# A change to a kernel

A Trainium2 kernel in raw Bass. Each change is traced through the code before it is run; then its result is given, and at the end why.

## The inputs

From the reference program:

~~~python
D_MODEL = 1024
BATCH = 1
SEQ = 128
DEPTH = 2
DEC_BATCH = 1
DEC_SEQ = 256
PAST_LEN = 128
GRID_W = 64
D_CONV = 512
CONV_WIDTH = 31
N_HEADS_B = 4
HEAD_DIM_B = 64
D_ATTN = N_HEADS_B * 2 * HEAD_DIM_B
D_IN_EVEN = 2 * D_CONV + 3 * D_ATTN
D_MIX_OUT = D_CONV + D_ATTN
N_FOURIER_GROUPS = 4
N_EXPERT_GROUPS = 4
EXPERTS_PER_GROUP = 4
N_EXPERTS = N_EXPERT_GROUPS * EXPERTS_PER_GROUP
TOP_K_IN_GROUP = 2
D_EXPERT = 512
ROPE_BASE = 10000.0
Q_BLOCK = 128
N_ATTN_LAYERS = (DEPTH + 1) // 2
N_FOURIER_LAYERS = DEPTH // 2
EPS = 1e-6
kernel_name = 'hybrid_diffusion_conv_diffattn_fnet_hmoe_step'
~~~

The reference program's inputs, by name, type and shape:

~~~text
x_prompt: float32 [1, 128, 1024]
x_sample: float32 [1, 256, 1024]
cache_k: float32 [1, 1, 128, 4, 128]
cache_v: float32 [1, 1, 128, 4, 128]
c: float32 [1, 1024]
c_ctx: float32 [1024]
w_mod: float32 [2, 1024, 6144]
b_mod: float32 [2, 6144]
norm1_g: float32 [2, 1024]
norm2_g: float32 [2, 1024]
w_in_even: float32 [1, 1024, 2560]
conv_w: float32 [1, 31, 512]
conv_b: float32 [1, 512]
conv_ln_g: float32 [1, 512]
conv_ln_b: float32 [1, 512]
lambda_q1: float32 [1, 64]
lambda_k1: float32 [1, 64]
lambda_q2: float32 [1, 64]
lambda_k2: float32 [1, 64]
subln_g: float32 [1, 128]
w_out_even: float32 [1, 1024, 1024]
w_fnet: float32 [1, 1024, 1024]
w_router_group: float32 [2, 1024, 4]
b_router_group: float32 [2, 4]
w_router_expert: float32 [2, 1024, 16]
b_router_expert: float32 [2, 16]
w_gate_exp: float32 [2, 16, 1024, 512]
w_up_exp: float32 [2, 16, 1024, 512]
w_down_exp: float32 [2, 16, 512, 1024]
final_norm_g: float32 [1024]
~~~

## The kernel

This version passes the check below. Parts that the changes do not touch are left out, as marked.

~~~python
import numpy as np
import concourse.bass as bass
from concourse import mybir
from contextlib import ExitStack
D = 1024
TOK = 384
TB = 3
NE = 16
SLOTS = 2 * TOK
F = 512
UNIT = 2048
RAW, SPL = 6, 3
# ... lines 13 to 18 left out
BIG = 100000.0
CAP = 96
GROUPS = 3
# ... lines 22 to 42 left out
C_ID, C_TRI, C_ONE = 0, 128, 256
# ... lines 44 to 48 left out
C_SC = 636
# ... lines 50 to 56 stand in the diff
    c = np.zeros((128, C_ALL), np.float32)
# ... lines 58 to 64 left out
        for half, pos in enumerate((j // 64, j % 64)):
# ... lines 66 to 71 left out
    for b in range(4):
        c[:, C_EP + 17 * b:C_EP + 17 * b + 16] = (CAP * b + p)[:, None]
        c[:, C_EP + 17 * b + 16] = BIG
        c[:, C_P + b] = p + CAP * b
# ... lines 76 to 81 stand in the diff
        c[:, C_SEL + i] = p % 32 == i
# ... lines 83 to 98 left out
def build(nc, x_prompt, x_sample, cache_k, cache_v, c, c_ctx, w_mod, b_mod, norm1_g, norm2_g, w_in_even,
# ... lines 100 to 103 left out
    f32, f32r, i32 = mybir.dt.float32, mybir.dt.float32r, mybir.dt.int32
    ACT, ALU, AX = mybir.ActivationFunctionType, mybir.AluOpType, mybir.AxisListType
    ds = bass.ds
    ctx = ExitStack()
    with ctx:
        def sem(name):
            return ctx.enter_context(nc.semaphore(name))
        at = [16512]
        def place(name, words, dt=f32, shape=None, over=None):
            off = over if over is not None else at[0]
            if over is None:
                at[0] += -(-4 * words // 32) * 32
            return nc.alloc_sbuf_tensor_at(name, [128] + list(shape or [words]), dt, offset=off)
# ... lines 117 to 123 left out
        o_th, o_tl = at[0], at[0] + 12 * D
# ... lines 125 to 134 left out
        par = place("par", 6 * D, f32, [3, 2, D])
        mrt = place("mrt", 768, f32, [3, 256], over=o_par + 16 * D)
        bz = place("bz", 1024, f32, [4, 256], over=o_par + 20 * D)
# ... lines 138 to 143 left out
        o_s = at[0]
# ... lines 145 to 151 left out
        xg = place("xg", 1024, over=o_s)
        xg1 = place("xg1", 1024, over=o_h)
        sg = place("sg", 512, over=o_s + 4096)
        hid = place("hid", 512, over=o_s + 6144)
        yrow = place("yrow", 1024, over=o_s + 8192)
        yT = place("yT", 3 * D, f32, [8, TOK], over=o_s + 4096)
        lgT = place("lgT", TOK, over=o_s + 16896)
# ... lines 159 to 165 stand in the diff
        hTo = place("hTo", 512, f32, [4, 128], over=o_s + 16384)
        P = place("P", 3072, f32, [2, 2, 768], over=o_s)
        dftt = place("dftt", 2304, over=o_s + 12288)
        assert o_s + 12288 + 9216 <= end_s
        cst = place("cst", C_N)
# ... lines 171 to 188 left out
        lams = place("lams", 8)
        sub = place("sub", 128)
        wr = place("wr", 160, f32, [8, 20])
        brt = place("brt", 40, f32, [2, 20])
# ... lines 193 to 198 stand in the diff
        mxi = place("mxi", 8, i32)
        assert at[0] <= 229344, at[0]
        ps = ctx.enter_context(nc.psum_tensor("ps", [128, 8, 512], f32))
        ident = cst[:, C_ID:C_ID + 128]
        modd = nc.dram_tensor("modd", [4, 2, 3, D], f32).ap()
        def quads(t, row):
            return t[row::32, :]
        modx = nc.dram_tensor("modx", [3, 2, 3 * D], f32).ap()
# ... lines 207 to 218 stand in the diff
        s_hf, s_hfa, s_mh, s_ml = sem("first_h"), sem("first_h_act"), sem("first_hi"), sem("first_lo")
        s_gate, s_plain, s_pev = sem("gates_in"), sem("plain_used"), sem("plain_evac")
        s_mxs, s_mset, s_mdone = [sem(f"products_stored{i}") for i in range(2)], sem("set_in"), sem("set_done")
        s_sq, s_rstd, s_h = sem("sq_sum"), sem("rstd"), sem("h_ready")
# ... lines 223 to 233 stand in the diff
        s_yo, s_y = sem("proj_added"), sem("y_ready")
# ... lines 235 to 242 left out
        s_xsc, s_xtp, s_xT = sem("x_scattered"), sem("x_picked"), sem("x_T")
        s_xg = [sem(f"x_gathered{i}") for i in range(2)]
        s_sg, s_hid, s_hT = sem("silu_gate"), sem("hidden"), sem("hid_T")
# ... lines 246 to 251 stand in the diff
        s_dch, s_pch, s_ach = sem("dve_chain"), sem("pool_chain"), sem("act_chain")
        OV = [{n: sem(f"ov{l}_{n}") for n in ("g", "i", "u", "tp", "xt", "sg", "hid", "htp", "ht", "y", "st")}
# ... lines 254 to 257 left out
        hid_ps = ps[:, 2:5, 0:256].rearrange("p s (g n) -> p s g n", g=2)
# ... lines 259 to 264 stand in the diff
        block = ctx.enter_context(nc.Block())
        @block.sync
        def _(sp):
# ... lines 268 to 281 left out
            def load(r, src, k=None):
                if r >= RAW:
                    sp.wait_ge(*freed(r - RAW))
                dst = raw[:, r % RAW, :]
# ... lines 286 to 296 left out
            def overflow_loads(l):
                O = OV[l]
# ... lines 299 to 355 left out
        def hold(pool, signal, value):
            pool.wait_ge(signal, value)
            pool.sem_inc(s_hold, 1)
        def overflow_pool(pool, l):
            O = OV[l]
            pool.wait_ge(s_mx, l + 1)
            cnt = pool.value_load(mxi[0:1, 0:1], min_val=0, max_val=TOK)
            with pool.If(cnt > CAP):
                for b in (1, 2, 3):
                    with pool.Fori(0, NE) as e:
                        n0 = NE * (b - 1)
                        hold(pool, O["i"], e + (17 * (b - 1) + 1))
                        pool.indirect_dma_start(
                            out=xg[0:CAP, :], out_offset=None, in_=xs,
                            in_offset=bass.IndirectOffsetOnAxis(ap=gix[0:CAP, 0:1], axis=0),
                            bounds_check=SLOTS - 1, oob_is_err=False).then_inc(O["g"], 16)
# ... lines 372 to 379 stand in the diff
            def link(ins):
                n[0] += 1
                ins.then_inc(s_pch, 1)
                pool.wait_ge(s_pch, n[0])
# ... lines 384 to 391 stand in the diff
                for c in range(3):
                    pool.dma_start(quads(bz[:, c, :], i), b_mod[0, D * c:D * c + D].rearrange("(j n) -> j n", j=4)).then_inc(s_bmod, 16)
                pool.dma_start(quads(bz[:, 3, :], i), norm1_g[0].rearrange("(j n) -> j n", j=4)).then_inc(s_bmod, 16)
            nc.gpsimd.memset(zpad[:], 0.0).then_inc(s_zp, 1)
            def load_par(m):
                for cond in range(2):
                    pool.dma_start(par[:, 0:2, cond, :], modd[m, cond, 0:2, :].partition_broadcast(128)).then_inc(s_par, 16)
            def load_gate(m):
                pool.dma_start(par[:, 2, :, :], modd[m, :, 2, :].partition_broadcast(128)).then_inc(s_gate, 16)
# ... lines 401 to 420 left out
            for l in range(2):
# ... lines 422 to 424 left out
                if l == 0:
                    pool.wait_ge(s_plain, 7)
                    for i, v in enumerate((lambda_q1, lambda_k1, lambda_q2, lambda_k2)):
                        pool.dma_start(lamv[:, i, :], v[0].partition_broadcast(128)).then_inc(s_yin, 16)
                    pool.dma_start(lnb[:, 0, :], conv_ln_g[0].partition_broadcast(128)).then_inc(s_yin, 16)
                    pool.dma_start(lnb[:, 1, :], conv_ln_b[0].partition_broadcast(128)).then_inc(s_yin, 16)
                    pool.dma_start(sub[:], subln_g[0].partition_broadcast(128)).then_inc(s_yin, 16)
                    for m in range(2):
                        pool.dma_start(brt[:, m, 0:4], b_router_group[m].partition_broadcast(128)).then_inc(s_yin, 16)
                        pool.dma_start(brt[:, m, 4:20], b_router_expert[m].partition_broadcast(128)).then_inc(s_yin, 16)
                    pool.wait_ge(s_h, 3)
                    pool.dma_start(ck[:], cache_k[0, 0].rearrange("s h e -> s (h e)")).then_inc(s_cach, 16)
                    pool.dma_start(cv[:], cache_v[0, 0].rearrange("s h e -> s (h e)")).then_inc(s_cach, 16)
                    def taps(t0, t1):
                        for tap in range(t0, t1):
                            pool.wait_ge(s_prod, tap + 1)
                            if tap > 1:
# ... lines 442 to 498 left out
                def gather(e):
                    for s in range(GROUPS):
                        pool.indirect_dma_start(
                            out=xg3[e % 2][:, s, :], out_offset=None, in_=xs4,
                            in_offset=bass.IndirectOffsetOnAxis(ap=stab[:, 16 * s + e:16 * s + e + 1], axis=0),
                            bounds_check=4 * SLOTS - 1, oob_is_err=False).then_inc(s_xg[e % 2], 16)
                def scatter(e):
                    pool.wait_ge(s_yev, NE * l + e + 1)
                    for s in range(GROUPS):
                        pool.indirect_dma_start(
                            out=ysl4, out_offset=bass.IndirectOffsetOnAxis(ap=stab[:, 16 * s + e:16 * s + e + 1], axis=0),
                            in_=yrow3[:, s, :], in_offset=None, bounds_check=4 * SLOTS - 1, oob_is_err=False).then_inc(s_ysc, 16)
                pool.wait_ge(s_zp, l + 2)
                pool.wait_ge(s_mx, l + 1)
                pool.wait_ge(s_xsc, 96 * (l + 1))
# ... lines 514 to 536 stand in the diff
                else:
                    pool.dma_start(par[:, 0, 0, :], final_norm_g.partition_broadcast(128)).then_inc(s_par, 16)
                if l == 0:
                    pool.wait_ge(s_gu, 1)
# ... lines 541 to 548 left out
        def _(pe):
            def mm(out, a, b, start, stop):
                return nc.tensor.matmul(out, a, b, start=start, stop=stop)
# ... lines 552 to 560 left out
            def plain(q, bank):
                r, kp = plain_ring(q), q % 4
                pe.wait_ge(s_raw[r % RAW], 16 * (r // RAW + 1))
                if q == 16:
                    pe.wait_ge(s_mrow, 3)
                if kp == 0 and q >= 20:
                    pe.wait_ge(s_pev, q // 4 - 4)
                w = raw[:, r % RAW, :].rearrange("p (k n) -> p k n", k=2)
                for k in range(2):
                    for j in range(4):
                        last = mm(ps[32 * j:32 * j + 32, bank, 0:256], cS[:, 2 * kp + k, :], w[:, k, 256 * j:256 * j + 256],
                                  kp + k == 0, kp + k == 4)
                last.then_inc(s_plain, 1)
# ... lines 574 to 583 left out
            def project(g0, l):
# ... lines 585 to 633 left out
                for t in range(TB):
                    last = mm(ps[:, 6, 20 * t:20 * t + 20], lgT[:, 128 * t:128 * t + 128], cst[:, C_SEL:C_SEL + 20], True, True)
                last.then_inc(s_lg, 1)
            pe.wait_ge(s_sil, 1)
            for q in range(4):
                plain(q, 6)
            pe.wait_ge(s_cst, 16)
# ... lines 641 to 651 stand in the diff
            for c in range(2):
# ... lines 653 to 657 left out
            for l in range(2):
                if l == 0:
# ... lines 660 to 687 left out
                    for q in range(8, 12):
                        plain(q, 7)
                    for i in range(4):
                        pe.wait_ge(s_qkv, i + 1)
                        qkv_unit(6 + i, 4 * (i % 2))
                    pe.wait_ge(s_qkv, 6)
                    pe.wait_ge(s_cach, 32)
                    srcs = [h[:, 0, 512:1024], h[:, 0, 0:512], ck[:, :], h[:, 1, 512:1024], h[:, 2, 512:1024],
                            h[:, 1, 0:512], h[:, 2, 0:512]]
                    for j, src in enumerate(srcs):
                        if j == 3:
# ... lines 699 to 794 left out
                tri, one = cst[:, C_TRI:C_TRI + 128], cst[:, C_ONE:C_ONE + 128]
                sel = rt[:, 320:368]
# ... lines 797 to 799 left out
                def count(n, i, by):
                    return n if i is None else i * (2 * by) + n
# ... lines 802 to 834 left out
                def expert(e, i=None):
                    pe.wait_ge(s_xT, count(NE * l + e + 1, i, 1))
                    if e or l:
                        pe.wait_ge(s_hid, count(NE * l + e, i, 1))
                    into_hidden(e, 0, i)
                    into_hidden(e, 1, i)
                    if e:
                        pe.wait_ge(s_hT, count(NE * l + e, i, 1))
                        if e > 1 or l:
                            pe.wait_ge(s_yev, count(NE * l + e - 1, i, 1))
                        out_of_hidden(e - 1, 0, i)
                        out_of_hidden(e - 1, 1, i)
# ... lines 847 to 858 left out
                O = OV[l]
                pe.wait_ge(s_mx, l + 1)
                cnt = pe.value_load(mxi[0:1, 0:1], min_val=0, max_val=TOK)
                with pe.If(cnt > CAP):
                    for b in (1, 2, 3):
                        with pe.Fori(0, NE) as e:
# ... lines 865 to 871 left out
                            for u in range(6):
                                if u == 4:
# ... lines 874 to 877 left out
                                    last.then_inc(O["htp"], 1)
                                    pe.wait_ge(O["ht"], e + (n0 + 1))
                                pe.wait_ge(O["w"][u % 2], e * 48 + 16 * (3 * n0 + u // 2 + 1))
                                if u < 4:
                                    w = wov[:, u % 2, :].rearrange("p (k n) -> p k n", k=4)
                                    for k in range(4):
                                        kk = 4 * (u % 2) + k
                                        last = mm(ps[0:CAP, 2 + u // 2, :], xTo[:, kk, 0:CAP], w[:, k, :], kk == 0, kk == 7)
                                else:
                                    w = wov[:, u % 2, :].rearrange("p (k n) -> p k n", k=2)
                                    for k in range(2):
                                        kk = 2 * (u - 4) + k
# ... lines 890 to 900 stand in the diff
            cnt = act.value_load(mxi[0:1, 0:1], min_val=0, max_val=TOK)
            with act.If(cnt > CAP):
                for b in (1, 2, 3):
                    with act.Fori(0, NE) as e:
                        n0 = NE * (b - 1)
                        act.wait_ge(O["tp"], e + (n0 + 1))
# ... lines 907 to 909 left out
                        last.then_inc(O["xt"], 1)
                        act.wait_ge(O["u"], e * 6 + (6 * n0 + 4))
                        nc.scalar.activation(sg[0:CAP, :], ps[0:CAP, 2, :], ACT.Silu).then_inc(O["sg"], 1)
                        act.wait_ge(O["htp"], e + (n0 + 1))
                        nc.scalar.activation(hTo[:, :, 0:CAP], ps[:, 4, :].rearrange("p (k n) -> p k n", k=4)[:, :, 0:CAP],
# ... lines 915 to 921 stand in the diff
                n = 16 * (ring(g) // RAW + 1)
                act.wait_ge(s_raw[ring(g) % RAW], n if i is None else i * 16 + n)
                if WF <= g < WF + SPL:
                    act.wait_ge(s_dn, 2 * NE)
                elif g >= SPL:
                    act.wait_ge(s_unit, g - SPL + 1 if i is None else i * 6 + (g - SPL + 1))
                nc.scalar.activation(H[:, g % SPL, :], raw[:, ring(g) % RAW, :], ACT.Copy).then_inc(s_hi, 1)
            def squares(added=None):
                for t in range(TB):
                    if added is not None:
                        act.wait_ge(s_gu, added + t + 1)
                    nc.scalar.activation(h[:, t, :], y[:, t, :], ACT.Square, accum_out=small[:, t:t + 1]).then_inc(s_sq, 1)
            def t_hi(r):
                for t in range(TB):
                    act.wait_ge(s_tp, 3 * r + t + 1)
                    for b in range(2):
                        nc.scalar.activation(hTh[:, 4 * b:4 * b + 4, 128 * t:128 * t + 128],
                                             ps[:, 2 * t + b, :].rearrange("p (k n) -> p k n", k=4), ACT.Copy).then_inc(s_th, 1)
            def f_hi(q):
                act.wait_ge(s_s2, q + 1)
                for oc in range(2):
                    nc.scalar.activation(hTh[:, 2 * q + oc, :], ps[:, 4 + 2 * (q % 2) + oc, 0:TOK], ACT.Copy).then_inc(s_fh, 1)
            act.dma_start(cT[:, 0, :], c_ctx.rearrange("(p k) -> p k", p=128)).then_inc(s_cT, 16)
            act.dma_start(cT[:, 1, :], c[0].rearrange("(p k) -> p k", p=128)).then_inc(s_cT, 16)
            act.dma_start(cst[:], consts[:, 0:C_N]).then_inc(s_cst, 16)
# ... lines 947 to 950 left out
            act.wait_ge(s_cz, 1)
# ... lines 952 to 958 stand in the diff
                if ci >= 2:
                    act.wait_ge(s_mxs[ci % 2], 32 * (ci // 2))
                nc.scalar.activation(mrow2[:, ci % 2, :], ps[:, bank, 0:256], ACT.Copy).then_inc(s_pev, 1)
                act.wait_ge(s_pev, ci + 1)
                for cond in range(2):
                    act.dma_start(modx[ci // 3, cond, D * (ci % 3):D * (ci % 3) + D].rearrange("(j n) -> j n", j=4),
                                  quads(mrow2[:, ci % 2, :], cond)).then_inc(s_mxs[ci % 2], 16)
            def count(n, i, by):
                return n if i is None else i * (2 * by) + n
            for l in range(2):
# ... lines 969 to 978 left out
                if l == 0:
# ... lines 980 to 997 left out
                    def sigmoid_out(j, b):
# ... lines 999 to 1001 left out
                        nc.scalar.activation(sig[:], ps[:, b:b + 2, 0:TOK], ACT.Sigmoid).then_inc(s_sig, 1)
                    def qkv_out(j, b, dst):
                        act.wait_ge(s_unit, WIN + j + 1)
                        nc.scalar.activation(dst, ps[:, b:b + 3, 0:256], ACT.Copy).then_inc(s_qkv, 1)
                    def products(t0, t1):
                        for tap in range(t0, t1):
                            src = zpad[:, 0, tap:tap + CL]
                            if tap:
                                if tap > 2:
# ... lines 1011 to 1017 stand in the diff
                    sigmoid_out(0, 6)
# ... lines 1019 to 1034 left out
                    qkv_out(7, 4, h[:, :, 768:1024])
# ... lines 1036 to 1042 stand in the diff
                        act.wait_ge(s_atp, j + 1)
                        nc.scalar.activation(dst, ps[:, j, :].rearrange("p (k n) -> p k n", k=4), ACT.Copy,
# ... lines 1045 to 1055 left out
                    for u in range(12):
# ... lines 1057 to 1071 left out
                        dst = cat[:, t, 512 + 128 * hd:640 + 128 * hd]
# ... lines 1073 to 1088 left out
                        chunk_out(j)
# ... lines 1090 to 1097 stand in the diff
                        act.wait_ge(s_s1, q + 1)
                        for jj in range(2):
                            nc.scalar.activation(
                                P[:, q % 2, jj, :].rearrange("p (s n) -> p s n", s=2)[:, :, 128:384],
                                ps[:, 2 * jj + 1, :].rearrange("p (s n) -> p s n", s=2), ACT.Copy).then_inc(s_Pa, 1)
# ... lines 1103 to 1109 left out
                nc.scalar.activation(lgT[:], ps[:, 7, 0:TOK], ACT.Copy).then_inc(s_lgc, 1)
                act.wait_ge(s_rg, 2 * l + 1)
                nc.scalar.activation(rt[:, 72:84], rt[:, 60:72], ACT.Exp).then_inc(s_re, 1)
                act.wait_ge(s_rg, 2 * l + 2)
                nc.scalar.activation(rt[:, 303:306], rt[:, 300:303], ACT.Exp).then_inc(s_re, 1)
                def silu_gate(e, i=None):
                    act.wait_ge(s_pair, count(2 * (NE * l + e + 1), i, 2))
                    if e or l:
                        act.wait_ge(s_hid, count(NE * l + e, i, 1))
# ... lines 1119 to 1127 stand in the diff
                        y_rows(e - 1, i)
                act.wait_ge(s_xtp, l + 1)
                for b in range(2):
                    last = nc.scalar.activation(
                        xT[:, 0, :, 128 * b:128 * b + 128].rearrange("p s (k n) -> p k s n", k=4),
# ... lines 1133 to 1139 stand in the diff
                    expert(3, i)
                expert(14)
                expert(15)
# ... lines 1143 to 1145 left out
            for t in range(TB):
                act.wait_ge(s_h, 12 + t + 1)
                dst = y_prompt[0] if t == 0 else y_sample[0, 128 * (t - 1):128 * t, :]
                act.dma_start(dst, h[:, t, :]).then_inc(s_out, 16)
            act.wait_ge(s_out, 48)
        def route(dve, link, l):
# ... lines 1152 to 1164 left out
            ml, d, oh1, sel, oh2, ml2, pos, t16 = (v(132, 16), v(180, 16), v(228, 16), v(320, 16), v(368, 16), v(416, 16),
                                                  v(464, 16), v(512, 16))
            m1, m2 = rt[:, 276:279], rt[:, 279:282]
            dm, r, w1, w2, rp = rt[:, 300:303], rt[:, 303:306], rt[:, 306:309], rt[:, 309:312], rt[:, 312:315]
            df, gt, mx = rt[:, 560:566], rt[:, 640:708], rt[:, 708:709]
# ... lines 1170 to 1191 left out
            V.tensor_tensor(sel, oh1, oh2, ALU.add).then_inc(s_sel, 1)
# ... lines 1193 to 1200 left out
            cnt, c01, tot, rank = v(512, 16), rt[:, 416:432], rt[:, 432:448], rt[:, 568:571].unsqueeze(2)
            link(V.tensor_copy(cnt, ps[:, 7, 48:96].rearrange("p (t w) -> p t w", t=3)))
            link(V.tensor_copy(pos, ps[:, 7, 0:48].rearrange("p (t w) -> p t w", t=3)))
            link(V.tensor_tensor(c01, cnt[:, 0, :], cnt[:, 1, :], ALU.add))
# ... lines 1205 to 1210 stand in the diff
            link(V.memset(rt[:, 592:640], 0.0))
            sums = [rt[:, 592:616], rt[:, 616:640]]
            link(V.tensor_tensor(tot, c01, cnt[:, 2, :], ALU.add))
            link(V.tensor_copy(sums[0][:, 8:24], tot))
            for i, k in enumerate((1, 2, 4, 8)):
                a, b = sums[i % 2], sums[1 - i % 2]
                link(V.tensor_tensor(b[:, 8:24], a[:, 8:24], a[:, 8 - k:24 - k], ALU.add))
            off = sums[1][:, 8:24]
# ... lines 1219 to 1223 left out
            V.tensor_copy(di[:, 0:6], df).then_inc(s_route, 1)
# ... lines 1225 to 1230 left out
            link(V.tensor_tensor(gtab[:, 0:68], gt, cst[:, C_EP:C_EP + 68], ALU.add))
            for s in range(GROUPS):
                link(V.tensor_scalar(gt[:, 0:16], tot, cst[:, C_ET + s:C_ET + s + 1], 4 * BIG, ALU.is_le, ALU.mult))
                link(V.tensor_scalar(gt[:, 16:32], off, 4.0, cst[:, C_ES + s:C_ES + s + 1], ALU.mult, ALU.add))
                link(V.tensor_tensor(stab[:, 16 * s:16 * s + 16], gt[:, 0:16], gt[:, 16:32], ALU.add))
# ... lines 1236 to 1241 stand in the diff
            def link(ins):
                n[0] += 1
                ins.then_inc(s_dch, 1)
                dve.wait_ge(s_dch, n[0])
            def rest(g, i=None):
                dve.wait_ge(s_hi, g + 1 if i is None else i * 6 + (g + 1))
                nc.vector.tensor_tensor(L[:, g % SPL, :], raw[:, ring(g) % RAW, :], H[:, g % SPL, :].bitcast(f32),
                                        ALU.subtract).then_inc(s_lo, 1)
            def count(n, i, by):
                return n if i is None else i * (2 * by) + n
# ... lines 1252 to 1289 left out
            def project(g0):
# ... lines 1291 to 1303 left out
                for j in range(4):
# ... lines 1305 to 1320 left out
                    if j == 0:
                        dve.wait_ge(s_cbp, l + 1)
                        nc.vector.tensor_tensor(cb[:], ps[:, 3, 64:104].rearrange("p (c w) -> p c w", c=2),
                                                brt[:, l, :].unsqueeze(1).to_broadcast([128, 2, 20]), ALU.add).then_inc(s_cb, 1)
                    if j == 3:
                        last.then_inc(s_hj, 1)
                        nc.vector.memset(rt[:, 719:720], 0.0).then_inc(s_y, 1)
# ... lines 1328 to 1333 stand in the diff
                    dve.wait_ge(s_rstd, 1)
                    for t in range(TB):
# ... lines 1336 to 1371 left out
                    def glu(i, b):
                        dve.wait_ge(s_unit, WIN + 2 * i + 2)
                        dve.wait_ge(s_sig, i + 1)
                        for t0, t1, o in ((0, 128, PAD), (128, 384, ZS)):
# ... lines 1376 to 1382 stand in the diff
                    rest(WIN + 4)
# ... lines 1384 to 1389 left out
                        taps(ALONE + 7 * i, ALONE + 7 * i + 7)
# ... lines 1391 to 1397 stand in the diff
                        nk = 128 if u < 4 else 384
                        dve.wait_ge(s_sc, u + 1)
                        b = 2 * (u % 2)
                        nc.vector.tensor_reduce(out=small[:, 64 + 2 * u:66 + 2 * u], in_=ps[:, b:b + 2, 0:nk], axis=AX.X,
# ... lines 1402 to 1469 left out
                def x_transposed(e, i=None):
                    dve.wait_ge(s_xT, count(NE * l + e, i, 1))
                    dve.wait_ge(s_xg[e % 2], count(48 * ((NE // 2 - 1 + e % 2) * l + (e + 1) // 2), i, 24))
                    if e > 1 or l:
                        dve.wait_ge(s_pair, count(2 * (NE * l + e - 1), i, 2))
                    nc.vector.transpose(xT[:, e % 2, :, :].rearrange("p s (k n) -> p s k n", k=8),
                                        xg3[e % 2].rearrange("p s (n k) -> p s k n", k=8)).then_inc(s_xT, 1)
                def hidden(e, i=None):
                    dve.wait_ge(s_sg, count(NE * l + e + 1, i, 1))
                    if e or l:
                        dve.wait_ge(s_hT, count(NE * l + e, i, 1))
                    nc.vector.tensor_tensor(hid3, hid_ps[:, :, 1, :], sg3, ALU.mult).then_inc(s_hid, 1)
                    dve.wait_ge(s_hid, count(NE * l + e + 1, i, 1))
                    if e > 1 or l:
                        dve.wait_ge(s_dn, count(2 * (NE * l + e - 1), i, 2))
                    nc.vector.transpose(hT[:, e % 2, :, :].rearrange("p s (k n) -> p s k n", k=4),
                                        hid3.rearrange("p s (n k) -> p s k n", k=4)).then_inc(s_hT, 1)
                def expert(e, i=None):
                    if e + 1 < NE:
                        x_transposed(e + 1, i)
# ... lines 1490 to 1500 stand in the diff
                    for b in (1, 2, 3):
                        if b > 1:
                            dve.wait_ge(O["i"], 17 * (b - 1))
                        nc.vector.tensor_copy(gix[:, 0:1], gtab[:, 17 * b:17 * b + 1]).then_inc(O["i"], 1)
                        with dve.Fori(0, NE) as e:
                            dve.wait_ge(O["sg"], e + (NE * (b - 1) + 1))
# ... lines 1507 to 1521 stand in the diff
            for t in range(TB):
                dve.wait_ge(s_rstd, 4 + t + 1)
                nc.vector.scalar_tensor_tensor(out=h[:, t, :], in0=y[:, t, :], scalar=small[:, 3 + t:4 + t],
                                               in1=par[:, 0, 0, :], op0=ALU.mult, op1=ALU.mult).then_inc(s_h, 1)
# ... lines 1526 to 1549 left out
~~~

## The check

Each version is built for the chip and then run in the instruction-level simulator with its race detector on. The run must end, and the outputs must be finite and agree with the reference within bounds. A version can fail by a data race, a semaphore race, a deadlock, NaN or inf, wrong values, a read of memory that it has not written, or a refusal by the build. The simulator fills memory that was never written with NaN and refuses most reads of bytes that still belong to an earlier tile.

## Change 1, to the kernel above

~~~diff
--- before.py
+++ after.py
@@ -50,7 +50,9 @@
 C_SEL = 637
 C_ES = 657
 C_ET = 660
-C_N = 663
+C_EU = 663
+C_N = 666
+LATE = 2
 C_ALL = C_N + 128
 W_IN_ORDER = (2, 0, 3, 1, 4, 5, 6, 7, 8, 9)
 def constants():
@@ -76,6 +78,7 @@
     for s in range(GROUPS):
         c[:, C_ES + s] = 4 * (32 * s + p % 32) + p // 32
         c[:, C_ET + s] = 32 * s + p % 32
+        c[:, C_EU + s] = 32 * s + p % 32 + 1
     c[:, C_HALF:C_HALF + 16] = -0.5
     c[:, C_N:C_ALL] = 1 + p[None, :]
     for i in range(20):
@@ -159,7 +162,10 @@
         junk = place("junk", 768, f32, [3, 256], over=o_s + 18432)
         ga = place("ga", 1024, over=o_s + 12288)
         gb = place("gb", 1024, over=o_s + 16384)
-        pairs = [(ga, gb), (xg, yrow), (place("ga2", 1024, over=o_th), place("gb2", 1024, over=o_th + 4096))]
+        pairs = [(xg1[:], h[:, 1, :]), (h[:, 2, :], xg[:]), (ga[:], gb[:])]
+        yrow15 = place("yrow15", 768, f32, [3, 256], over=o_th + 9216)
+        share = place("share", LATE * GROUPS * TOK, f32, [LATE, GROUPS, TOK], over=o_tl)
+        wrow = place("wrow", 4 * TOK, f32, [4, TOK], over=o_s + 12288)
         oh = place("oh", 288, f32, [3, CAP], over=o_s + 12288)
         iota = place("iota", 128, over=o_s + 16384)
         xTo = place("xTo", 1024, f32, [8, 128], over=o_s + 12288)
@@ -193,6 +199,9 @@
         small = place("small", 160)
         rt = place("rt", 720)
         di = place("di", 8, i32)
+        die = place("die", 8, i32)
+        dio = place("dio", 8, i32)
+        wcol = place("wcol", 64, f32, [2, 32])
         gtab = place("gtab", 68, i32)
         stab = place("stab", 48, i32)
         gix = place("gix", 8, i32)
@@ -207,12 +216,13 @@
         xs = nc.dram_tensor("xs", [SLOTS, D], f32).ap()
         xs4 = xs.rearrange("r (j n) -> (r j) n", j=4)
         ysl = nc.dram_tensor("ysl", [SLOTS, D], f32).ap()
+        wcd = nc.dram_tensor("wcd", [2, 12, 128], f32).ap()
         ysl4 = ysl.rearrange("r (j n) -> (r j) n", j=4)
         s_raw = [sem(f"raw_loaded{i}") for i in range(RING)]
         s_hi, s_lo, s_unit = sem("unit_rounded"), sem("unit_split"), sem("unit_used")
         s_pair, s_dn = sem("gate_up_used"), sem("down_used")
         s_cst, s_small, s_yin, s_cT = sem("consts_in"), sem("small_in"), sem("y_in"), sem("cond_in")
-        s_bmod, s_zb = sem("bias_in"), sem("bias_zero")
+        s_bmod = sem("bias_in")
         s_sil, s_cz = sem("cond_silu"), sem("cond_zero")
         s_mrow, s_mst, s_par = sem("mod_row"), sem("gate_stored"), sem("par_in")
         s_yx, s_mtp, s_mcol = sem("x_in"), sem("mod_transposed"), sem("mod_columns")
@@ -223,11 +233,11 @@
         s_tp, s_th, s_tl = sem("transposed"), sem("t_hi"), sem("t_lo")
         s_sig, s_z, s_qkv = sem("sigmoid"), sem("glu"), sem("qkv_out")
         s_zp, s_rope = sem("pads_zero"), sem("rope")
-        s_cwt, s_cw = sem("taps_transposed"), sem("taps_ready")
+        s_cw = sem("taps_transposed_then_ready")
         s_cach, s_kv = sem("cache_in"), sem("kv_stored")
         s_atp, s_aT, s_sc, s_nm, s_p = sem("qk_transposed"), sem("qk_T"), sem("scores"), sem("neg_max"), sem("probs")
         s_w, s_wtp, s_wT, s_pv, s_o = sem("weights"), sem("w_transposed"), sem("w_T"), sem("pv"), sem("o_out")
-        s_lam, s_le, s_rso, s_on = sem("lam_dots"), sem("lam_exp"), sem("o_rstd"), sem("o_normed")
+        s_lam, s_rso, s_on = sem("lam_dots_then_exps"), sem("o_rstd"), sem("o_normed")
         s_tap, s_prod, s_ptap = sem("taps_added"), sem("tap_products"), sem("tap_products_added")
         s_conv, s_ztp, s_zv, s_rsz, s_zn, s_zs = (sem("conv_done"), sem("z_transposed"), sem("z_var"), sem("z_rstd"),
                                                  sem("z_normed"), sem("z_silu"))
@@ -246,6 +256,7 @@
         s_yev, s_ysc = sem("y_evac"), sem("y_scattered")
         s_iota, s_oh = sem("slots_in"), sem("slots_of_tokens")
         s_ga, s_gu = [sem(f"pair_gathered{t}") for t in range(TB)], sem("pair_used")
+        s_wcol, s_wrow, s_oc = sem("late_columns_then_pairs_zero"), sem("late_rows"), sem("late_added")
         s_dft, s_s1, s_Pa, s_Pd, s_s2 = sem("dft_in"), sem("dft_stage1"), sem("P_act"), sem("P_dve"), sem("dft_stage2")
         s_fh, s_fl = sem("f_hi"), sem("f_lo")
         s_out, s_hold = sem("out_stored"), sem("pool_held")
@@ -259,6 +270,7 @@
         sg3 = sg[:, 0:384].rearrange("p (s n) -> p s n", s=GROUPS)
         hid3 = hid[:, 0:384].rearrange("p (s n) -> p s n", s=GROUPS)
         yrow3 = yrow[:, 0:768].rearrange("p (s n) -> p s n", s=GROUPS)
+        late_ps = [ps[:, 0:4, 0:256], ps[:, 4:8, 256:512], ps[:, 0:4, 256:512]]
         xg3 = [t[:, 0:768].rearrange("p (s n) -> p s n", s=GROUPS) for t in (xg, xg1)]
         def expert_src(l, e, u):
             return wexp[u // 2][l, ds(e, 1), :, (u % 2) * UNIT:(u % 2 + 1) * UNIT].rearrange("a p n -> p (a n)")
@@ -372,8 +384,15 @@
                         hold(pool, O["y"], e * 2 + (2 * n0 + 2))
                         pool.indirect_dma_start(
                             out=ysl, out_offset=bass.IndirectOffsetOnAxis(ap=gix[0:CAP, 0:1], axis=0),
-                            in_=yrow[0:CAP, :], in_offset=None, bounds_check=SLOTS - 1, oob_is_err=False).then_inc(O["st"], 16)
+                            in_=h[0:CAP, 2, :], in_offset=None, bounds_check=SLOTS - 1, oob_is_err=False).then_inc(O["st"], 16)
                         hold(pool, O["st"], e * 16 + 16 * (n0 + 1))
+                for t in range(TB):
+                    hold(pool, O["i"], 51 + t + 1)
+                    for k, dst in enumerate(pairs[0]):
+                        pool.indirect_dma_start(
+                            out=dst, out_offset=None, in_=ysl,
+                            in_offset=bass.IndirectOffsetOnAxis(ap=dio[:, 3 * k + t:3 * k + t + 1], axis=0),
+                            bounds_check=SLOTS - 1, oob_is_err=False).then_inc(O["g"], 16)
         @block.gpsimd
         def _(pool):
             n = [0]
@@ -384,8 +403,7 @@
             def root(out, in_, tmp, scale, w, done):
                 link(nc.gpsimd.tensor_scalar(tmp, in_, scale, EPS, ALU.mult, ALU.add))
                 nc.gpsimd.tensor_tensor(out, tmp, cst[:, C_HALF:C_HALF + w], ALU.pow).then_inc(done, 1)
-            nc.gpsimd.memset(bz[:], 0.0).then_inc(s_zb, 1)
-            pool.wait_ge(s_zb, 1)
+            link(nc.gpsimd.memset(bz[:], 0.0))
             pool.dma_start(cwr[0:31, :], conv_w[0]).then_inc(s_small, 16)
             pool.dma_start(cwr[31:32, :], conv_b[0:1, :]).then_inc(s_small, 16)
             for i in range(2):
@@ -514,23 +532,22 @@
                 pool.wait_ge(s_xtp, l + 1)
                 gather(1)
                 gather(2)
-                for e in range(1, NE):
+                for e in range(1, NE - LATE + 1):
                     if e + 2 < NE:
                         pool.wait_ge(s_xT, NE * l + e + 1)
                         gather(e + 2)
-                    if e == NE - 2 and l == 0:
+                    if e == NE - 4 and l == 0:
                         finish(2)
                     scatter(e - 1)
-                scatter(NE - 1)
-                pool.wait_ge(s_ysc, 768 * (l + 1))
-                overflow_pool(pool, l)
+                pool.wait_ge(s_ysc, 48 * (NE - LATE) * (l + 1))
+                pool.wait_ge(s_wcol, 2 * l + 2)
                 for t in range(TB):
                     for k, dst in enumerate(pairs[t]):
                         pool.indirect_dma_start(
-                            out=dst[:], out_offset=None, in_=ysl,
-                            in_offset=bass.IndirectOffsetOnAxis(ap=di[:, 3 * k + t:3 * k + t + 1], axis=0),
+                            out=dst, out_offset=None, in_=ysl,
+                            in_offset=bass.IndirectOffsetOnAxis(ap=die[:, 3 * k + t:3 * k + t + 1], axis=0),
                             bounds_check=SLOTS - 1, oob_is_err=False).then_inc(s_ga[t], 16)
-                pool.wait_ge(s_dn, 2 * NE * (l + 1))
+                overflow_pool(pool, l)
                 if l == 0:
                     pool.wait_ge(s_mdone, 32)
                     load_par(2)
@@ -641,11 +658,11 @@
             pe.wait_ge(s_small, 32)
             for i in range(4):
                 last = nc.tensor.transpose(ps[:, 5, 32 * i:32 * i + 32], cwr[0:32, 128 * i:128 * i + 128], cst[0:32, 0:32])
-            last.then_inc(s_cwt, 1)
+            last.then_inc(s_cw, 1)
             for t in range(TB):
                 pe.wait_ge(s_h, t + 1)
                 if t == 2:
-                    pe.wait_ge(s_cw, 1)
+                    pe.wait_ge(s_cw, 2)
                 transposed(h, 0, t)
                 plain(4 + t, 7)
             plain(7, 7)
@@ -890,11 +907,26 @@
                                         for o in range(2):
                                             last = mm(ps[0:CAP, 5 + o, :], hTo[:, kk, 0:CAP], w[:, k, 512 * o:512 * o + 512], kk == 0, kk == 3)
                                 last.then_inc(O["u"], 1)
+                    pe.wait_ge(O["y"], 6 * NE)
+                def late(t, e):
+                    rows = (yrow3, yrow15)[e]
+                    for s in range(GROUPS):
+                        for j in range(4):
+                            g = slice(32 * j, 32 * j + 32)
+                            last = mm(late_ps[t][:, j, :], share[g, e, s, 128 * t:128 * t + 128], rows[g, s, :],
+                                      e + s == 0, e + s == LATE + GROUPS - 2)
+                    return last
+                late(0, 0)
+                pe.wait_ge(s_yev, NE * (l + 1))
+                late(0, 1).then_inc(s_oc, 1)
+                late(1, 0)
+                late(1, 1).then_inc(s_oc, 1)
+                pe.wait_ge(s_gu, 3 * l + 1)
+                late(2, 0)
+                late(2, 1).then_inc(s_oc, 1)
                 if l == 0:
-                    for t in range(TB):
-                        pe.wait_ge(s_ga[t], 32)
                     for q in range(40, 48):
-                        plain(q, q // 44)
+                        plain(q, 4 + q // 44)
         def overflow_act(act, l):
             O = OV[l]
             act.wait_ge(s_mx, l + 1)
@@ -915,7 +947,7 @@
                                              ACT.Copy).then_inc(O["ht"], 1)
                         act.wait_ge(O["u"], e * 6 + (6 * n0 + 6))
                         for o in range(2):
-                            nc.scalar.activation(yrow[0:CAP, 512 * o:512 * o + 512], ps[0:CAP, 5 + o, :], ACT.Copy).then_inc(O["y"], 1)
+                            nc.scalar.activation(h[0:CAP, 2, 512 * o:512 * o + 512], ps[0:CAP, 5 + o, :], ACT.Copy).then_inc(O["y"], 1)
         @block.scalar
         def _(act):
             def split(g, i=None):
@@ -952,7 +984,7 @@
             nc.scalar.activation(cS[:, :, 0:2].rearrange("p k c -> p c k"), cT[:], ACT.Silu).then_inc(s_sil, 1)
             act.wait_ge(s_yx, 32)
             squares()
-            act.wait_ge(s_cwt, 1)
+            act.wait_ge(s_cw, 1)
             nc.scalar.activation(cw[:].rearrange("p a b -> p (a b)"), ps[:, 5, 0:128], ACT.Copy).then_inc(s_cw, 1)
             def rows(ci, bank):
                 act.wait_ge(s_plain, 4 * ci + 16)
@@ -1011,7 +1043,7 @@
                                     act.wait_ge(s_ptap, tap - 2)
                                 ins = nc.scalar.activation(prod[:, tap % 2, :], src, ACT.Copy, scale=cw[:, 0, tap:tap + 1])
                             else:
-                                act.wait_ge(s_cw, 1)
+                                act.wait_ge(s_cw, 2)
                                 act.wait_ge(s_z, 2)
                                 ins = nc.scalar.activation(conv[:, 0, :], src, ACT.Identity, bias=cw[:, 0, 31:32], scale=cw[:, 0, 0:1])
                             ins.then_inc(s_prod, 1)
@@ -1036,7 +1068,7 @@
                     qkv_out(8, 0, vt[:, :, 0:256])
                     qkv_out(9, 4, vt[:, :, 256:512])
                     act.wait_ge(s_lam, 1)
-                    nc.scalar.activation(lams[:, 2:4], lams[:, 0:2], ACT.Exp).then_inc(s_le, 1)
+                    nc.scalar.activation(lams[:, 2:4], lams[:, 0:2], ACT.Exp).then_inc(s_lam, 1)
                     dsts = [kT[:, :, 0:128], qT[:, :, 0:128], kT[:, :, 128:256], kT[:, :, 256:384], kT[:, :, 384:512],
                             qT[:, :, 128:256], qT[:, :, 256:384]]
                     for j, dst in enumerate(dsts):
@@ -1090,8 +1122,8 @@
                 else:
                     router_in(1)
                     squares(0)
-                    rows(7, 0)
-                    rows(8, 1)
+                    rows(7, 4)
+                    rows(8, 5)
                     for j in range(SPL):
                         split(WF + j)
                     for q in range(4):
@@ -1119,9 +1151,9 @@
                     nc.scalar.activation(sg3, hid_ps[:, :, 0, :], ACT.Silu).then_inc(s_sg, 1)
                 def y_rows(e, i=None):
                     act.wait_ge(s_dn, count(2 * (NE * l + e + 1), i, 2))
-                    if e or l:
-                        act.wait_ge(s_ysc, count(48 * (NE * l + e), i, 48))
-                    nc.scalar.activation(yrow3, ps[:, 5:8, 0:256], ACT.Copy).then_inc(s_yev, 1)
+                    if (e or l) and e + 1 < NE:
+                        act.wait_ge(s_ysc, count(48 * ((NE - LATE) * l + e), i, 48))
+                    nc.scalar.activation(yrow15[:] if e + 1 == NE else yrow3, ps[:, 5:8, 0:256], ACT.Copy).then_inc(s_yev, 1)
                 def expert(e, i=None):
                     silu_gate(e, i)
                     if e:
@@ -1133,7 +1165,12 @@
                         ps[:, b, :].rearrange("p (k n) -> p k n", k=4)[:, :, 0:CAP].rearrange("p k (s n) -> p k s n", s=GROUPS), ACT.Copy)
                 last.then_inc(s_xT, 1)
                 expert(0)
+                act.wait_ge(s_wcol, 2 * l + 1)
+                for a in range(4):
+                    act.dma_start(wcd[l, :, 32 * a:32 * a + 32], wcol[32 * a:32 * a + 12, 1, :]).then_inc(s_wrow, 16)
                 expert(1)
+                act.wait_ge(s_wrow, 80 * l + 64)
+                act.dma_start(wrow[:], wcd[l].rearrange("(q t) p -> q (t p)", q=4).partition_broadcast(128)).then_inc(s_wrow, 16)
                 with act.Fori(0, 6) as i:
                     nc.scalar.activation(small[:, 159:160], cst[:, C_ONE:C_ONE + 1], ACT.Silu).then_inc(s_ach, 1)
                     expert(2, i)
@@ -1205,6 +1242,9 @@
             link(V.tensor_tensor(pos[:, 1, :], pos[:, 1, :], cnt[:, 0, :], ALU.add))
             link(V.tensor_tensor(pos[:, 2, :], pos[:, 2, :], c01, ALU.add))
             link(V.scalar_tensor_tensor(out=rank, in0=pos[:, :, 0:1], scalar=1.0, in1=sel[:, :, 0:1], op0=ALU.add, op1=ALU.mult))
+            col = wcol[:, 0, 0:12].rearrange("p (q t) -> p t q", q=4)
+            link(V.scalar_tensor_tensor(out=col[:, :, 0:2], in0=pos[:, :, NE - LATE:NE], scalar=1.0, in1=sel[:, :, NE - LATE:NE],
+                                        op0=ALU.add, op1=ALU.mult))
             dve.wait_ge(s_iota, 16 * (l + 1))
             V.tensor_tensor(oh[:], iota[:, 0:CAP].unsqueeze(1).to_broadcast([128, 3, CAP]), rank.to_broadcast([128, 3, CAP]),
                             ALU.is_equal).then_inc(s_oh, 1)
@@ -1236,6 +1276,22 @@
             link(V.tensor_reduce(out=mx, in_=tot, axis=AX.X, op=ALU.max))
             V.tensor_copy(mxi[:, 0:1], mx).then_inc(s_mx, 1)
             dve.wait_ge(s_mx, l + 1)
+            place_in, over, early = rt[:, 0:6], rt[:, 6:12], rt[:, 12:18]
+            for k, one in enumerate((oh1, oh2)):
+                link(V.tensor_tensor(t16, one, off.unsqueeze(1).to_broadcast([128, 3, 16]), ALU.mult))
+                link(V.tensor_reduce(out=place_in[:, 3 * k:3 * k + 3], in_=t16, axis=AX.X, op=ALU.add))
+            link(V.tensor_tensor(place_in, df, place_in, ALU.subtract))
+            link(V.tensor_scalar(over, place_in, float(CAP), BIG, ALU.is_lt, ALU.mult))
+            V.tensor_tensor(dio[:, 0:6], over, df, ALU.add)
+            link(V.tensor_scalar(early, place_in, float(CAP), BIG, ALU.is_ge, ALU.mult))
+            link(V.tensor_tensor(early, early, df, ALU.add))
+            link(V.tensor_scalar(over, df, off[:, NE - LATE:NE - LATE + 1], BIG, ALU.is_ge, ALU.mult))
+            V.tensor_tensor(die[:, 0:6], early, over, ALU.add)
+            share1, share2 = rt[:, 18:24].rearrange("p (t e) -> p t e", t=3), rt[:, 24:30].rearrange("p (t e) -> p t e", t=3)
+            link(V.tensor_tensor(share1, oh1[:, :, NE - LATE:NE], w1.unsqueeze(2).to_broadcast([128, 3, LATE]), ALU.mult))
+            link(V.tensor_tensor(share2, oh2[:, :, NE - LATE:NE], w2.unsqueeze(2).to_broadcast([128, 3, LATE]), ALU.mult))
+            link(V.tensor_tensor(col[:, :, 2:4], share1, share2, ALU.add))
+            V.transpose(wcol[:, 1, :], wcol[:, 0, :]).then_inc(s_wcol, 1)
         @block.vector
         def _(dve):
             n = [0]
@@ -1328,6 +1384,7 @@
                     if j == 0:
                         rest(g0 + SPL)
             nc.vector.memset(cS[:], 0.0).then_inc(s_cz, 1)
+            nc.vector.memset(wcol[:], 0.0)
             for l in range(2):
                 if l == 0:
                     dve.wait_ge(s_yx, 32)
@@ -1376,7 +1433,7 @@
                             nc.vector.tensor_tensor(zpad[:, 2 * i:2 * i + 2, o:o + t1 - t0], ps[:, b:b + 2, t0:t1], sig[:, :, t0:t1],
                                                     ALU.mult).then_inc(s_z, 1)
                     dve.wait_ge(s_zp, 1)
-                    dve.wait_ge(s_cw, 1)
+                    dve.wait_ge(s_cw, 2)
                     rest(WIN + 3)
                     glu(0, 0)
                     taps(0, 2)
@@ -1391,7 +1448,7 @@
                     dve.wait_ge(s_plain, 12)
                     nc.vector.tensor_tensor(mrt[:, 2, :], ps[:, 7, 0:256], bz[:, 2, :], ALU.add).then_inc(s_mrow, 1)
                     taps(ALONE + 28, FIRST)
-                    dve.wait_ge(s_le, 1)
+                    dve.wait_ge(s_lam, 2)
                     link(nc.vector.tensor_tensor(lams[:, 4:5], lams[:, 3:4], lams[:, 2:3], ALU.subtract))
                     link(nc.vector.tensor_scalar(lams[:, 5:6], lams[:, 4:5], -0.2, None, ALU.add))
                     def neg_max(u):
@@ -1490,11 +1547,31 @@
                     hidden(e, i)
                 expert(0)
                 expert(1)
+                dve.wait_ge(s_wrow, 80 * (l + 1))
+                for e in range(LATE):
+                    for s in range(GROUPS):
+                        nc.vector.scalar_tensor_tensor(out=share[:, e, s, :], in0=wrow[:, e, :], scalar=cst[:, C_EU + s:C_EU + s + 1],
+                                                       in1=wrow[:, LATE + e, :], op0=ALU.is_equal, op1=ALU.mult)
+                nc.vector.memset(h[:, 1:3, :], 0.0)
                 with dve.Fori(0, 6) as i:
                     expert(2, i)
                     expert(3, i)
-                expert(14)
-                expert(15)
+                x_transposed(15)
+                dve.wait_ge(s_xT, NE * l + 16)
+                for t in (xg1, xg, ga, gb):
+                    last = nc.vector.memset(t[:], 0.0)
+                last.then_inc(s_wcol, 1)
+                hidden(14)
+                hidden(15)
+                dve.wait_ge(s_gate, 32 * (l + 1))
+                for t in range(TB):
+                    dve.wait_ge(s_ga[t], 32 * (l + 1))
+                    first, second = pairs[t]
+                    link(nc.vector.tensor_scalar(first, first, rt[:, 306 + t:307 + t], None, ALU.mult))
+                    link(nc.vector.scalar_tensor_tensor(out=second, in0=second, scalar=rt[:, 309 + t:310 + t], in1=first,
+                                                        op0=ALU.mult, op1=ALU.add))
+                    link(nc.vector.tensor_tensor(second, second, par[:, 2, min(t, 1), :], ALU.mult))
+                    link(nc.vector.tensor_tensor(y[:, t, :], y[:, t, :], second, ALU.add))
                 O = OV[l]
                 cnt = dve.value_load(mxi[0:1, 0:1], min_val=0, max_val=TOK)
                 with dve.If(cnt > CAP):
@@ -1507,15 +1584,25 @@
                             nc.vector.tensor_tensor(hid[0:CAP, :], ps[0:CAP, 3, :], sg[0:CAP, :], ALU.mult).then_inc(O["hid"], 1)
                             dve.wait_ge(O["st"], e * 16 + 16 * (NE * (b - 1) + 1))
                             nc.vector.tensor_copy(gix[:, 0:1], gtab[:, ds(e + (17 * b + 1), 1)]).then_inc(O["i"], 1)
-                dve.wait_ge(s_gate, 32 * (l + 1))
+                    first, second = pairs[0]
+                    for t in range(TB):
+                        nc.vector.memset(first, 0.0)
+                        nc.vector.memset(second, 0.0).then_inc(O["i"], 1)
+                        dve.wait_ge(O["g"], 48 * NE + 32 * (t + 1))
+                        nc.vector.tensor_scalar(first, first, rt[:, 306 + t:307 + t], None, ALU.mult).then_inc(O["hid"], 1)
+                        dve.wait_ge(O["hid"], 3 * NE + 4 * t + 1)
+                        nc.vector.scalar_tensor_tensor(out=second, in0=second, scalar=rt[:, 309 + t:310 + t], in1=first,
+                                                       op0=ALU.mult, op1=ALU.add).then_inc(O["hid"], 1)
+                        dve.wait_ge(O["hid"], 3 * NE + 4 * t + 2)
+                        nc.vector.tensor_tensor(second, second, par[:, 2, min(t, 1), :], ALU.mult).then_inc(O["hid"], 1)
+                        dve.wait_ge(O["hid"], 3 * NE + 4 * t + 3)
+                        nc.vector.tensor_tensor(y[:, t, :], y[:, t, :], second, ALU.add).then_inc(O["hid"], 1)
+                        dve.wait_ge(O["hid"], 3 * NE + 4 * t + 4)
                 for t in range(TB):
-                    dve.wait_ge(s_ga[t], 32 * (l + 1))
-                    ga, gb = pairs[t]
-                    link(nc.vector.tensor_scalar(ga[:], ga[:], rt[:, 306 + t:307 + t], None, ALU.mult))
-                    link(nc.vector.scalar_tensor_tensor(out=gb[:], in0=gb[:], scalar=rt[:, 309 + t:310 + t], in1=ga[:],
-                                                        op0=ALU.mult, op1=ALU.add))
-                    link(nc.vector.tensor_tensor(gb[:], gb[:], par[:, 2, min(t, 1), :], ALU.mult))
-                    nc.vector.tensor_tensor(y[:, t, :], y[:, t, :], gb[:], ALU.add).then_inc(s_gu, 1)
+                    dve.wait_ge(s_oc, 3 * l + t + 1)
+                    rows = h[:, t, :].rearrange("p (j n) -> p j n", j=4)
+                    link(nc.vector.tensor_tensor(rows, late_ps[t], par[:, 2, min(t, 1), :].rearrange("p (j n) -> p j n", j=4), ALU.mult))
+                    nc.vector.tensor_tensor(y[:, t, :], y[:, t, :], h[:, t, :], ALU.add).then_inc(s_gu, 1)
                 dve.wait_ge(s_gu, 3 * l + 3)
                 nc.vector.memset(rt[:, 719:720], 0.0).then_inc(s_y, 1)
             dve.wait_ge(s_par, 112)
~~~

### Trace

1. The diff, in order.
- Constants: `C_EU` (3 columns), `C_N` 666, `LATE = 2`.
- SBUF: `pairs` becomes (xg1, h1), (h2, xg), (ga, gb). `yrow15`, `share` and `wrow` are overlays; `die`, `dio` and `wcol` are new.
- DRAM gains `wcd`. Semaphores lose `s_zb`, `s_cwt`, `s_le` and gain `s_wcol`, `s_wrow`, `s_oc`.
- PSUM: `late_ps` is banks 0-3 columns 0:256, banks 4-7 columns 256:512, banks 0-3 columns 256:512.
- Pool: 14 scatters, early gathers through `die`, then overflow with `dio` gathers. `finish(2)` moves earlier and the `s_dn` wait goes.
- PE: `late`, and plains 40-47 move to banks 4 and 5; the `s_ga` waits go.
- ACT: overflow output goes to h2, `wcd`/`wrow` DMAs are added, and rows 7 and 8 read banks 4 and 5.
- DVE: routing tables, shares, pair zeroing, pair sums, overflow sums and late sums.

2. Merged semaphores. `s_cw` goes to 1 from PE and to 2 from ACT, which waits for 1; consumers wait for 2. `s_lam` is 1 for the dots and 2 from ACT's Exp after its wait for 1. `s_wcol` is 2l+1 from the transpose and 2l+2 from the memset, both on DVE. Each order is forced. The bz memset through `link` is waited for by Pool itself.

3. Routing. Is each choice counted exactly once? `place_in` is df minus the expert's offset. `die` gets BIG for place >= 96 or df >= off[14]; `dio` gets BIG for place < 96. Experts 14 and 15 below place 96 remain for `share`. BIG exceeds SLOTS-1 = 767, so skipped gathers leave zeroed buffers. The cases partition.

4. Late rows. `col` puts position+1 in q = 0, 1 and weight in q = 2, 3. The 32x32 transpose gives `wcol[32a+r, 1, c]` for token 32a+c, and the four DMAs store it as `wcd[l, r, 32a+c]`. ACT waits 80l+64 and then broadcasts; DVE waits 80(l+1). For l=0 these are 64 and 80, for l=1 144 and 160. `C_EU` is 32s + p%32 + 1, matching position+1. Unused columns 12:32 of wcol are zeroed at the start.

5. Does DVE's wait for `s_wrow` block ACT? It stands after DVE `expert(1)`. ACT needs pair 1 and hidden 0, both already fed by DVE by then. No cycle.

6. Overlays. `wrow` covers o_s+12288 to 18432, over oh, iota and lgT. oh has been consumed by s_xtp, which ACT waited for. DVE reads wrow into `share` before zeroing ga and gb. `share` is 9216 bytes inside the 12288 at o_tl; the names placed over o_th and o_tl in 125-134 are left out. `h[:, 1:3]` is zeroed after DVE has waited for a gather that follows `s_xsc`.

7. Counts. Fourteen scatters make 672. `y_rows(e)` waits 48(14l+e): e=0, l=1 gives 672, e=14, l=0 gives 672. e=15 writes yrow15 without a wait, and yrow keeps expert 14 for PE. xg and xg1 are zeroed after `s_xT` NE*l+16, so the last transpose has read them. Pair gathers follow s_wcol 2l+2, and DVE waits `s_ga` 32(l+1).

8. Zero shares times stale rows: could NaN enter? Slots past an expert's count hold stale rows, and 0 times NaN would spread over tokens. xg1 is an overlay of h. The first half of o_s has left-out users, but the base version already transposes the same stale xg rows, and nothing shown puts NaN there.

9. Overflow. O["i"] reaches 51 after three rounds of 17, then 52, 53, 54. O["g"] is 48*16 = 768, then +32 each. O["hid"] is 48, then +4 each. O["y"] ends at 96 = 6*NE. All agree. Overflow uses of xg, ga and gb follow DVE's pair sums, and yrow is untouched.

10. The late matmuls. Row tile j always writes bank j of its group, so no two row tiles share a bank within a group; start is only at e+s = 0 and stop at 3. `late(0, 0)` uses banks 0-3 while ACT may still read banks 5-7 for y_rows(15). `pe.wait_ge(s_yev, NE * (l + 1))` comes before banks 4-7 are written. The wait that shows yrow holds expert 14 would sit in the left-out tail at 847-858.

11. DVE against PE on these banks. DVE reads `late_ps[0]` after s_oc 1 while PE writes banks 4-7: disjoint. `late(2, ...)` returns to banks 0-3 after `pe.wait_ge(s_gu, 3 * l + 1)`, so token block 0 has been read. DVE then reads `late_ps[1]`, banks 4-7, for t=1.

12. What holds PE off bank 4? At l=0 PE follows late(2, 1) with `plain(q, 4 + q // 44)`: q=40-43 write bank 4 and 44-47 bank 5, columns 0:256. Its waits are `s_raw` and, for q=40, `s_pev` 6; for q=44, `s_pev` 7. `s_pev` counts ACT evacuations, and `s_raw` counts weight loads; the shown lines tie neither to `s_gu` 2. PE has only s_gu 1, that is t=0. DVE's t=1 multiply reads bank 4 at columns 256:512 in all partitions, and plain writes bank 4 in all four quadrants.

13. Are different columns enough? The Trainium skill's PSUM page says that TensorE writing and VectorE reading one bank and quadrant collide even at disjoint columns. Program order on PE orders nothing on DVE. In time, 24 float32 matmuls of late(2) stand between s_gu 1 and plain 40, while DVE's t=1 read is one 1024-element instruction. An actual overlap is therefore unlikely, but no semaphore forbids it. Bank 5 has the same gap, though q=44 comes later and also waits for row 6's evacuation.

14. Remaining places. rows(7, 4) and rows(8, 5) wait s_plain 44 and 48, matching the new banks. Stage 2 of the DFT in banks 4-7 needs P from ACT, which comes after rows. dftt goes over ga and gb; the wait for s_gu 1 now implies that pairs, overflow and wrow are finished. P over yrow is written after PE's stage 1, behind late. SBUF growth is about 350 bytes, and the total cannot be formed. The semaphore count is unchanged.

15. Weighing. Values, counts and progress close. The one open place is PE's plains 40 to 47 in banks 4 and 5 against DVE's read of `late_ps[1]`, where PE does not await s_gu 2. A detector that judges by ordering will report it as a PSUM bank conflict; one that needs overlap in time would probably let it through. The forecast is a race, with moderate confidence.

Verdict before the run: it fails with a data race (chance of passing: 45 in 100).

### Result

The version failed with a data race.

~~~text
PsumBankConflict: PSUM bank conflict (core 0): PE WRITE(ps) and the earlier DVE READ(ps) both use PSUM bank 4, partitions 0-31, and nothing orders them: the earlier instruction is DVE instruction #416 and engine PE is only synchronized with DVE instructions through #415.
Prior Instruction I-8462 : DVE TensorTensor wait:S[late_added]>=2 out=[dt.float32@h_54_set+1024:[[3072, 128], [1, 1024]]] in=[dt.float32@ps_set+2304:[[4096, 128], [512, 4], [1, 256]], dt.float32@par_64_set+5120:[[6144, 128], [1, 1024]]] op=AluOpType.mult  update:S[dve_chain]++1
Current Instruction I-4925 :  PE Matmult wait:S[plain_evac]>=6 out=[dt.float32@ps_set+2048:[[4096, 32], [1, 256]]] in=[dt.float32@raw_49_set:[[12288, 128], [1, 256]], dt.float32@cS_100_set:[[256, 128], [1, 32]]] start_tensor_calc=True stop_tensor_calc=False tile_size=(128, 32) tile_position=(0, 0) 
~~~

## Trying a fix

Step 12 found this fault. DVE #416 is the t=1 multiply reading `late_ps[1]`, bank 4; PE's Matmult, waiting for `plain_evac` 6, is `plain(40, 4)`. PE needs `s_gu` 2, raised after that read. One wait before the loop also covers bank 5.

~~~diff
--- before.py
+++ after.py
@@ -926,4 +926,5 @@
                 late(2, 1).then_inc(s_oc, 1)
                 if l == 0:
+                    pe.wait_ge(s_gu, 2)
                     for q in range(40, 48):
                         plain(q, 4 + q // 44)
~~~

At l=0 the second `s_gu` increment follows the t=1 multiply, so PE enters banks 4 and 5 only after that read. DVE reaches it with `s_oc` 2, which PE has already issued, so no cycle arises. The t=2 read uses banks 0-3, away from plains 40-47; layer 1's first writes there likely follow `s_gu` 3 through the norm. Left-out overlays and the space total remain the risk, so a pass is likely. Chance of passing: 85 in 100.

The patched version passed the check.

The run confirms that the added wait closes the reported conflict and that the check then passes; the patched version was not run on a chip. It cures the fault, for banks 4 and 5 alike. It gives up the overlap of plains 40 to 47 with DVE's t = 1 multiply, and also with the t = 1 add, which reads no PSUM. The forecast's order of layer 1 behind `s_gu` 3 rests on left-out lines.

## Why change 1 failed

The deciding rule is the one that step 13 takes from the Trainium skill's PSUM page: a TensorE write and a VectorE read of one bank and quadrant collide even at disjoint columns when they run at the same time, with an error and mostly wrong data for the reader.

Before the change these plains wrote banks 0 and 1, and DVE's pair sums there read only SBUF, so these sums left no read of PSUM for the plains to wait for.

A chip would be harmed whenever the two overlap in time. How often they would is not run.

The trace in hindsight. The forecast was right, and by the reported cause: steps 12 and 13 named it. The deciding steps that hold are 11, 12 and 13.

Step 15's "Values, counts and progress close" was out of reach of the first run, which stopped at the conflict. The patched version changes no value and no count, and its pass agrees with that step for the inputs of the check. Recounted: 672 scatter increments, `O["i"]` 51, `O["hid"]` 48, `O["y"]` 96, 24 matmuls in `late(2, ...)`, 352 bytes of growth.

Steps 6, 8 and 10 rested partly on left-out lines: the names placed at `o_th` and `o_tl`, the first users of `o_s`, and PE's tail before the overflow. Step 13's "unlikely" overlap was a guess.

The result settles step 15's doubt: the checker judges by ordering, and different columns do not excuse the pair.

To carry over. When matmuls are moved to other PSUM banks, list the last VectorE and the last ScalarE access, read or write, of each new bank in the quadrants that the matmuls write, in any column. Check that what TensorE has waited for covers those very accesses, and not only the one of the block before.
